# Bidirectional RWKV mixing and grouped-query attention, gated, projected, residual and RMS-normalised

A Trainium2 kernel in Tile, and a series of changes to it. Each change is traced through the code, then its result is given.

The kernel normalises and transposes the input, then streams weight strips through TensorE, splitting each operand into a high and a low part and adding three products in a PSUM tile `acc`. A planner, `Weave`, interleaves these dense steps with the recurrence tasks (`lowrank`, `stage_a`, `tile_task`, `stage_e`) and later with the attention tasks (`q_task`, `unit`), using a virtual clock, priorities and flags such as `B{i}`, `D{i}` and `U{u}`. PE instructions keep the order in which the planner writes them, because `manual_schedule` covers that engine. The other engines are scheduled by the framework, which also inserts all semaphores and hands out the slots of each tag. Gated branch sums then go through the output projection, the residual addition and a final normalisation.

## The inputs

The reference program's inputs, by name, type and shape:

~~~text
x: float32 [1, 512, 2048]
norm_g: float32 [1, 2048]
w_in: float32 [1, 2048, 11008]
shift_mu: float32 [1, 2, 3328]
w0: float32 [1, 2, 1024]
w_up: float32 [1, 2, 64, 1024]
a0: float32 [1, 2, 1024]
a_up: float32 [1, 2, 64, 1024]
k_k: float32 [1, 1024]
k_a: float32 [1, 1024]
r_k: float32 [1, 1024]
gn_w: float32 [1, 1024]
gn_b: float32 [1, 1024]
q_norm_g: float32 [1, 64]
k_norm_g: float32 [1, 64]
w_branch_rwkv: float32 [1, 1024, 2048]
w_branch_attn: float32 [1, 1024, 2048]
w_out: float32 [1, 2048, 2048]
final_norm_g: float32 [2048]
~~~

## The kernel

This version passes the check below.

~~~python
from contextlib import ExitStack, nullcontext
import numpy as np
import concourse.bass as bass
import concourse.tile as tile
from concourse import mybir
F32 = mybir.dt.float32
F32R = mybir.dt.float32r
AF = mybir.ActivationFunctionType
ALU = mybir.AluOpType
AX = mybir.AxisListType
PSUM = bass.MemoryType.PSUM
DRAM = bass.MemoryType.DRAM
T = 512
D = 2048
NKT = 16
C = 64
NC = T // C
NT = 8
NSTRIP = 86
HS = float(np.exp(-0.5))
NORM_EPS = 1e-6
GN_EPS = 64e-5
S_R, S_K, S_V, S_WD, S_AD, S_Z, S_Q, S_KA, S_VA, S_ZA, S_GR, S_GA = 0, 8, 16, 24, 25, 26, 34, 42, 44, 46, 54, 70
P_NG, P_MU0, P_MU1, P_W0, P_A0, P_KK, P_KA, P_RK, P_GW, P_GB, P_QG, P_KG = 0, 16, 42, 68, 84, 100, 108, 116, 124, 132, 140, 141
NPAR = 142
def constants():
    ident = np.eye(128, dtype=np.float32)
    s = np.arange(128)[:, None] % C
    t = np.arange(C)[None, :]
    mk = np.zeros((128, 2, 2, 2, C), np.float32)
    for d in range(2):
        strict = (t > s) if d == 0 else (t < s)
        incl = (t >= s) if d == 0 else (t <= s)
        mk[:, d, 0, 0], mk[:, d, 0, 1] = strict, incl
        mk[:, d, 1, 0], mk[:, d, 1, 1] = incl, strict
    reset = np.ones((128, T), np.float32)
    reset[:, ::C] = 0.0
    half = np.arange(128)[:, None] // C
    hs = (half == np.arange(2)[None, :]).astype(np.float32)
    blk = (half == np.arange(128)[None, :] // C).astype(np.float32)
    j = np.arange(32)[None, :]
    low = (np.arange(128)[:, None] % 32 > j).astype(np.float32)
    one = (np.arange(128)[:, None] % 32 == j).astype(np.float32)
    small = np.concatenate([ident, mk.reshape(128, 512), reset, hs, blk, low, one], axis=1)
    f32 = np.float32
    rows = T // 64
    row = np.repeat(np.arange(rows, dtype=f32), 64)
    col = np.tile(np.arange(64, dtype=f32), rows)
    freqs = (f32(10000.0) ** (-np.arange(0, 32, 2, dtype=f32) / f32(32))).astype(f32)
    ang = np.concatenate([row[:, None] * freqs, col[:, None] * freqs], axis=-1).astype(f32)
    cos, sin = np.cos(ang).astype(f32).T, np.sin(ang).astype(f32).T
    ch = (np.arange(128) % 64) // 2
    sign = np.where(np.arange(128) % 2 == 0, -1.0, 1.0).astype(f32)[:, None]
    rope = np.concatenate([cos[ch], sin[ch] * sign], axis=1)
    return np.ascontiguousarray(small), np.ascontiguousarray(rope)
K_ID, K_MK, K_RST, K_HS, K_BLK, K_LOW, K_ONE = 0, 128, 640, 1152, 1154, 1282, 1314
NCON = 1346
def layout(inputs):
    a = {n: np.asarray(v) for n, v in inputs.items()}
    cols = lambda v: v.reshape(-1, 128).T
    rep = lambda v: np.concatenate([v, v]).reshape(128, 1)
    mu = a["shift_mu"][0]
    par = np.concatenate([
        cols(a["norm_g"][0]), cols(mu[0]), cols(mu[1]),
        cols(a["w0"][0]), cols(a["a0"][0]),
        cols(a["k_k"][0]), cols(a["k_a"][0]), cols(a["r_k"][0]),
        cols(a["gn_w"][0]), cols(a["gn_b"][0]),
        rep(a["q_norm_g"][0]), rep(a["k_norm_g"][0])], axis=1)
    up = np.concatenate([a["w_up"][0], a["a_up"][0]])
    up = np.concatenate([up, up], axis=1)
    up = up.reshape(4, 128, NT, 128).transpose(2, 1, 0, 3)
    strips = lambda w, n: w.reshape(w.shape[0] // 128, 128, n, 128).transpose(2, 1, 0, 3)
    con, rope = constants()
    out = dict(
        x=a["x"][0], par=par, up=up,
        w_in=strips(a["w_in"][0], NSTRIP),
        wbr=strips(a["w_branch_rwkv"][0], 16),
        wba=strips(a["w_branch_attn"][0], 16),
        wo=a["w_out"][0].reshape(16, 128, 4, 512).transpose(2, 1, 0, 3),
        fg=np.broadcast_to(a["final_norm_g"][None], (128, D)),
        con=con, rope=rope)
    return {n: np.ascontiguousarray(v) for n, v in out.items()}
class Weave:
    UNIT = 217
    LAG = 100
    def __init__(self, dense):
        self.t = 0
        self.dense = dense
        self.tasks = []
        self.flags = {}
        self.seq = 0
        self.free = {}
    def after(self, cost, *ops):
        t = self.t + cost
        for eng, dur in ops:
            if eng:
                t = max(t, self.free.get(eng, 0))
                self.free[eng] = t + dur
            t += dur + self.LAG
        return t - self.t - cost
    def flag(self, name, lag=0):
        self.flags[name] = self.t + lag
    def has(self, name):
        return name in self.flags and self.flags[name] <= self.t
    def add(self, prio, gen):
        self.tasks.append([prio, self.seq, self.t, None, gen])
        self.seq += 1
    def run(self, keep=False):
        while self.tasks or (not keep and not self.dense.empty()):
            ready = [k for k in self.tasks if k[2] <= self.t and (k[3] is None or self.has(k[3]))]
            if ready:
                k = min(ready)
                try:
                    cost, wait, need = next(k[4])
                    self.t += cost
                    k[2], k[3] = self.t + wait, need
                except StopIteration:
                    self.tasks.remove(k)
            elif self.dense.step(self):
                self.t += self.UNIT
            else:
                times = [k[2] for k in self.tasks if k[3] is None or k[3] in self.flags]
                times += [self.flags[k[3]] for k in self.tasks if k[3] in self.flags]
                times = [v for v in times if v > self.t]
                assert times, "stuck"
                self.t = min(times)
class Dense:
    AHEAD = 3
    def __init__(self, load, mult):
        self.load, self.mult = load, mult
        self.strips = []
        self.queue = []
        self.pending = None
    def add(self, spec, need=None):
        self.strips.append((need, spec))
    def empty(self):
        return not (self.strips or self.queue or self.pending)
    def _feed(self, weave):
        while len(self.queue) < self.AHEAD:
            if self.pending is None:
                for j, (need, spec) in enumerate(self.strips):
                    if need is None or weave.has(need):
                        del self.strips[j]
                        self.pending = [spec, 0]
                        if "pre" in spec:
                            spec["pre"]()
                        break
                else:
                    return
            spec, q = self.pending
            weave.after(0, ("a", 480), ("v", 600))
            self.queue.append([spec, q, self.load(spec, q), 0])
            self.pending = [spec, q + 1] if q + 1 < spec["nq"] else None
    def step(self, weave):
        self._feed(weave)
        if not self.queue:
            return False
        part = self.queue[0]
        spec, q, w, j = part
        self.mult(spec, q, w, j)
        part[3] += 1
        if part[3] == 12:
            self.queue.pop(0)
            if q + 1 == spec["nq"]:
                spec["done"](spec["acc"])
                if "flag" in spec:
                    weave.flag(spec["flag"], 3000)
        return True
OPT = dict(manual=True, tls=True, sub="dve", subwait=50000, fwait=6000, gn=15000, u1=0, u2=0, c1=700, c2=700, c3=1150, fly=6, scale='pool', prb=5)
def context(nc):
    return tile.TileContext(nc, schedule_with_timeline_sim=OPT["tls"])
def emit(nc, tc, A, out, dbg=None):
    with (tc.manual_schedule(engines={mybir.EngineType.PE}) if OPT["manual"] else nullcontext()):
        emit_all(nc, tc, A, out, dbg)
def emit_all(nc, tc, A, out, dbg):
    ve, ac, po, pe, sp = nc.vector, nc.scalar, nc.gpsimd, nc.tensor, nc.sync
    def f(ap):
        return ap.bitcast(F32)
    def tap(name, ap):
        if dbg is not None and name in dbg:
            sp.dma_start(out=dbg[name], in_=ap)
    top = ExitStack()
    cp = top.enter_context(tc.tile_pool(name="cp", bufs=1))
    big = top.enter_context(tc.tile_pool(name="big", bufs=1))
    wp = top.enter_context(tc.tile_pool(name="wp", bufs=2))
    ps = top.enter_context(tc.tile_pool(name="ps", bufs=2, space=PSUM))
    dr = top.enter_context(tc.tile_pool(name="dr", bufs=1, space=DRAM))
    con = cp.tile([128, NCON], F32, name="con")
    par = cp.tile([128, NPAR], F32, name="par")
    ident = con[:, K_ID:K_ID + 128]
    mk = con[:, K_MK:K_MK + 512].rearrange("p (d e t) -> p d e t", d=2, e=2)
    rst = con[:, K_RST:K_RST + T]
    hs2 = con[:, K_HS:K_HS + 2]
    blk = cp.tile([128, 128], F32R, name="blk")
    der = cp.tile([128, 66], F32, name="der")
    mhalf = cp.tile([128, 16], F32, name="mhalf")
    c0 = der[:, 0:26]
    oka = der[:, 26:34]
    wah = der[:, 34:66]
    pc = lambda i: par[:, i:i + 1]
    ch = lambda ap: ap.rearrange("p (c t) -> p c t", t=C)
    lo_, hi_ = slice(0, 64), slice(64, 128)
    def rsqrt(dst, src, n):
        po.tensor_tensor(out=dst, in0=src, in1=mhalf[:, :n], op=ALU.pow)
    def split(dst_hi, dst_lo, src, eng=None):
        ac.copy(dst_hi, src)
        (eng or ve).tensor_tensor(out=dst_lo, in0=src, in1=f(dst_hi), op=ALU.subtract)
    fsp = dr.tile([NSTRIP - S_Z, 128, T], F32, name="fsp")
    osp = dr.tile([NT, 128, T], F32, name="osp")
    tsp = dr.tile([NT, 128, 4, T], F32, name="tsp")
    hh = big.tile([128, NKT, T], F32R, name="hh", tag="hi")
    hl = big.tile([128, NKT, T], F32R, name="hl", tag="lo")
    def load(spec, q):
        raw = wp.tile([128, 4, 128], F32, tag="raw", name="raw", bufs=4)
        sp.dma_start(out=raw, in_=spec["src"][:, q * 4:(q + 1) * 4, :])
        wh = wp.tile([128, 4, 128], F32R, tag="wh", name="wh", bufs=3)
        wl = wp.tile([128, 4, 128], F32R, tag="wl", name="wl", bufs=3)
        split(wh, wl, raw)
        return wh, wl
    def mult(spec, q, w, jj):
        j, u = jj // 3, jj % 3
        kt = q * 4 + j
        if kt == 0 and u == 0:
            spec["acc"] = ps.tile([128, T], F32, tag="acc", name="acc", bufs=2)
        acc, (xh, xl) = spec["acc"], spec["x"]
        last = kt == spec["nq"] * 4 - 1
        pe.matmul(acc, lhsT=w[1 if u == 2 else 0][:, j, :], rhs=(xl if u == 1 else xh)[:, kt, :],
                  start=(kt == 0 and u == 0), stop=(last and u == 2))
    dense = Dense(load, mult)
    W = Weave(dense)
    def strip(s, done, need=None, flag=None):
        spec = dict(src=A["w_in"][s], nq=4, x=(hh, hl), done=done)
        if flag:
            spec["flag"] = flag
        dense.add(spec, need)
    def shifted(acc, s, dst):
        ac.activation(dst, acc, AF.Copy, scale=c0[:, s:s + 1])
        ve.scalar_tensor_tensor(out=dst[:, 1:T], in0=acc[:, 0:T - 1], scalar=pc(P_MU0 + s), in1=dst[:, 1:T], op0=ALU.mult, op1=ALU.add)
        ve.scalar_tensor_tensor(out=dst[:, 0:T - 1], in0=acc[:, 1:T], scalar=pc(P_MU1 + s), in1=dst[:, 0:T - 1], op0=ALU.mult, op1=ALU.add)
    with tc.tile_pool(name="xp", bufs=1) as xp, tc.tile_pool(name="xps", bufs=3, space=PSUM) as xps:
        xt = []
        for tt in range(4):
            t_ = xp.tile([128, D], F32, name=f"x{tt}")
            sp.dma_start(out=t_, in_=A["x"][tt * 128:(tt + 1) * 128, :])
            xt.append(t_)
            if tt == 0:
                ac.dma_start(out=con, in_=A["con"])
                ac.dma_start(out=par, in_=A["par"])
        po.memset(mhalf, -0.5)
        ac.copy(blk, con[:, K_BLK:K_BLK + 128])
        ve.tensor_tensor(out=c0, in0=par[:, P_MU0:P_MU0 + 26], in1=par[:, P_MU1:P_MU1 + 26], op=ALU.add)
        ve.tensor_scalar(out=c0, in0=c0, scalar1=-1.0, scalar2=1.0, op0=ALU.mult, op1=ALU.add)
        ve.tensor_scalar(out=oka, in0=par[:, P_KA:P_KA + 8], scalar1=-1.0, scalar2=1.0, op0=ALU.mult, op1=ALU.add)
        ve.tensor_scalar(out=wah, in0=par[:, P_W0:P_W0 + 32], scalar1=0.5, scalar2=None, op0=ALU.mult)
        for tt in range(4):
            sq = xp.tile([128, D], F32, name="xsq", tag="xsq", bufs=1)
            ss = xp.tile([128, 2], F32, name=f"ss{tt}")
            ac.activation(sq, xt[tt], AF.Square, accum_out=ss[:, 0:1])
            ve.tensor_scalar(out=ss[:, 0:1], in0=ss[:, 0:1], scalar1=1.0 / D, scalar2=NORM_EPS, op0=ALU.mult, op1=ALU.add)
            rsqrt(ss[:, 1:2], ss[:, 0:1], 1)
            ve.tensor_scalar(out=xt[tt], in0=xt[tt], scalar1=ss[:, 1:2], scalar2=None, op0=ALU.mult)
        for kt in range(NKT):
            pt = xps.tile([128, T], F32, name="xT", tag="xT")
            for tt in range(4):
                pe.transpose(pt[:, tt * 128:(tt + 1) * 128], xt[tt][:, kt * 128:(kt + 1) * 128], ident)
            ac.activation(hh[:, kt, :], pt, AF.Copy, scale=pc(P_NG + kt))
            ve.scalar_tensor_tensor(out=hl[:, kt, :], in0=pt, scalar=pc(P_NG + kt), in1=f(hh[:, kt, :]), op0=ALU.mult, op1=ALU.subtract)
    ra = ExitStack()
    rw = ra.enter_context(tc.tile_pool(name="rw", bufs=1))
    pr_ = ra.enter_context(tc.tile_pool(name="psr", bufs=3, space=PSUM))
    def g_tile(nm):
        return pr_.tile([128, T], F32, tag="g", name=nm, bufs=3)
    def c_tile(nm):
        return pr_.tile([128, T], F32, tag="c", name=nm, bufs=3)
    AL = rw.tile([128, 2, NC, 2, 128], F32, name="AL")
    L2 = rw.tile([128, 2, NC, 2, 128], F32, name="L2")
    XP = rw.tile([128, 2, NC, 128], F32, name="XP")
    LQ = rw.tile([128, NC, 128], F32, name="LQ")
    po.memset(L2, 0.0)
    po.memset(XP, 0.0)
    po.memset(LQ, 0.0)
    L2b = L2.rearrange("p d c e (h t) -> p d c (e h) t", h=2)
    def temp(nm, dt=F32):
        return rw.tile([128, T], dt, name=nm, tag="e", bufs=4)
    st = rw.tile([128, 4, T], F32R, name="st", tag="lb")
    def lowrank_in(base, s):
        def done(acc):
            y = temp("lw")
            shifted(acc, s, y)
            if base == 0:
                ac.activation(y, y, AF.Tanh)
            for d in range(2):
                a0, b0 = (0, 64) if d == 0 else (64, 0)
                ac.copy(st[a0:a0 + 64, base + d], y[a0:a0 + 64])
                ve.tensor_tensor(out=st[b0:b0 + 64, base + d], in0=y[a0:a0 + 64], in1=f(st[a0:a0 + 64, base + d]), op=ALU.subtract)
        return done
    def lowrank():
        yield 0, 0, "ad"
        for i in range(NT):
            ur = rw.tile([128, 4, 128], F32, name="ur", tag="e", bufs=4)
            uh = rw.tile([128, 4, 128], F32R, name="uh", tag="e", bufs=4)
            ul = rw.tile([128, 4, 128], F32R, name="ul", tag="e", bufs=4)
            ac.dma_start(out=ur, in_=A["up"][i])
            split(uh, ul, ur)
            yield 0, 3000, None
            for j in range(4):
                pw = g_tile("pw")
                pe.matmul(pw, lhsT=uh[:, j, :], rhs=st[:, j], start=True, stop=False)
                pe.matmul(pw, lhsT=ul[:, j, :], rhs=st[:, j], start=False, stop=True)
                col = j * 8 + i
                la = temp("la0")
                ac.activation(la, pw, AF.Tanh, scale=0.5, bias=wah[:, col:col + 1])
                ac.dma_start(out=tsp[i, :, j], in_=la)
                yield 432, 600, None
            W.flag(f"low{i}", 3000)
        W.flag("low")
    rkv = {}
    def shift_strip(nm, i, s):
        def done(acc):
            dst = rw.tile([128, T], F32, name=nm, tag=nm)
            rkv[nm, i] = dst
            shifted(acc, s, dst)
        strip(s, done, need=None if i == 0 else f"B{i - 1}", flag=f"{nm}{i}")
    def filler(s):
        def done(acc):
            tg = wp.tile([128, T], F32, tag="tg", name="tg", bufs=2)
            if S_Q <= s < S_ZA:
                ac.copy(tg, acc)
            else:
                ac.activation(tg, acc, AF.Tanh, scale=0.5)
                if s < S_GR:
                    ve.scalar_tensor_tensor(out=tg, in0=tg, scalar=1.0, in1=acc, op0=ALU.add, op1=ALU.mult)
            ac.dma_start(out=fsp[s - S_Z], in_=tg)
        strip(s, done)
    fact = {}
    def stage_a(i):
        for nm in ("k", "r", "v"):
            yield 0, 0, f"{nm}{i}"
        yield 0, 0, f"low{i}"
        if i:
            yield 0, 0, f"B{i - 1}"
        k, r, v = rkv["k", i], rkv["r", i], rkv["v", i]
        la = rw.tile([128, 4, T], F32, name="la")
        sp.dma_start(out=la, in_=tsp[i])
        kk = rw.tile([128, T], F32, name="kk")
        sq = temp("sq")
        ac.activation(sq, k, AF.Square, scale=pc(P_KK + i))
        ac.activation(kk, k, AF.Copy, scale=pc(P_KK + i))
        yield 0, 1500, None
        pss = g_tile("pss")
        for tt in range(4):
            pe.matmul(pss[:, 2 * tt:2 * tt + 2], lhsT=sq[:, tt * 128:(tt + 1) * 128], rhs=hs2, start=True, stop=True)
        rs = rw.tile([128, 16], F32, name="rs")
        ve.tensor_scalar(out=rs[:, 0:8], in0=pss[:, 0:8], scalar1=1e-24, scalar2=None, op0=ALU.max)
        rsqrt(rs[:, 8:16], rs[:, 0:8], 8)
        rb = temp("rb").rearrange("p (t h c) -> p t h c", t=4, h=2)
        ve.tensor_copy(rb, rs[:, 8:16].rearrange("p (t h) -> p t h", h=2).unsqueeze(3).to_broadcast([128, 4, 2, C]))
        ve.tensor_scalar(out=la, in0=la, scalar1=0.5, scalar2=0.5, op0=ALU.mult, op1=ALU.add)
        yield 250, 4500, None
        prb = g_tile("prb")
        for tt in range(4):
            pe.transpose(prb[:, tt * 128:(tt + 1) * 128], rb[:, tt].rearrange("p h c -> p (h c)"), ident)
        ve.tensor_tensor(out=kk, in0=kk, in1=prb, op=ALU.mult)
        ks = rw.tile([128, T], F32, name="ks", bufs=2)
        dirs = []
        BK = rw.tile([128, 2, NC, 128], F32, name="BK", tag="bko")
        PC = rw.tile([128, 2, NC], F32, name="PC", bufs=2)
        for d in range(2):
            sg, a = la[:, d], la[:, 2 + d]
            cs = temp("cs0") if d == 0 else rw.tile([128, T], F32, name="cs1")
            ve.tensor_tensor_scan(cs, rst, sg, 0.0, ALU.mult, ALU.add)
            if d == 0:
                po.tensor_tensor(out=sg, in0=cs, in1=sg, op=ALU.subtract)
                ci, ce = cs, sg
            else:
                ve.tensor_tensor(out=ch(cs), in0=ch(cs)[:, :, C - 1:C].to_broadcast([128, NC, C]), in1=ch(cs), op=ALU.subtract)
                po.tensor_tensor(out=sg, in0=cs, in1=sg, op=ALU.add)
                ci, ce = sg, cs
            ke = ks if d == 0 else temp("ke1")
            ve.tensor_scalar(out=ke, in0=a, scalar1=pc(P_KA + i), scalar2=oka[:, i:i + 1], op0=ALU.mult, op1=ALU.add)
            po.tensor_tensor(out=ke, in0=ke, in1=k, op=ALU.mult)
            po.tensor_tensor(out=a, in0=a, in1=kk, op=ALU.mult)
            e2 = rw.tile([128, T], F32, name=f"e2{d}")
            ac.activation(e2, ci, AF.Exp, scale=-HS)
            ac.activation(ci, ci, AF.Exp, scale=HS)
            ac.activation(ce, ce, AF.Exp, scale=-HS)
            po.tensor_scalar(out=PC[:, d, :].unsqueeze(2), in0=ch(e2)[:, :, C - 1:C] if d == 0 else ch(e2)[:, :, 0:1],
                             scalar1=1.0, scalar2=0.0, op0=ALU.mult, op1=ALU.add)
            for src, s0 in ((a, 0), (ke, 1)):
                for h0 in (0, 64):
                    sl = s0 if h0 == 0 else 1 - s0
                    ve.tensor_tensor(out=BK[h0:h0 + 64, d, :, sl * C:(sl + 1) * C], in0=ch(src)[h0:h0 + 64], in1=ch(ci)[h0:h0 + 64], op=ALU.mult)
            dirs.append((ce, e2))
        po.tensor_tensor(out=ks, in0=ks, in1=ke, op=ALU.add)
        ve.scalar_tensor_tensor(out=ks, in0=r, scalar=pc(P_RK + i), in1=ks, op0=ALU.mult, op1=ALU.mult)
        fact[i] = (kk, ks, dirs, BK, PC)
        W.flag(f"A{i}", 6000)
        yield 428, 0, None
    def tile_task(i):
        yield 0, 0, f"A{i}"
        yield 0, 0, f"D{i - 1}" if i else "low"
        r, v = rkv["r", i], rkv["v", i]
        kk, ks, dirs, BK, PC = fact[i]
        for d in range(2):
            e1, e2 = dirs[d]
            for h0, eo, sl in ((0, 0, 0), (64, 1, 1)):
                ve.scalar_tensor_tensor(out=AL[h0:h0 + 64, d, :, eo, sl * C:(sl + 1) * C], in0=ch(kk)[h0:h0 + 64], scalar=-1.0,
                                        in1=ch(e1)[h0:h0 + 64], op0=ALU.mult, op1=ALU.mult)
            for h0, eo, sl in ((0, 0, 1), (64, 1, 0)):
                (po if d else ve).tensor_tensor(out=AL[h0:h0 + 64, d, :, eo, sl * C:(sl + 1) * C], in0=ch(r)[h0:h0 + 64], in1=ch(e2)[h0:h0 + 64], op=ALU.mult)
        yield 0, OPT['fwait'], None
        LB = rw.tile([128, 2, NC, C], F32, name="LB", tag="lb")
        for c in range(0, NC, 2):
            two = slice(c, c + 2)
            lr = []
            for eo in range(2):
                h0 = 64 * eo
                p_ = g_tile("lr").rearrange("p (d c t) -> p d c t", d=2, c=2)
                for d in range(2):
                    for j in range(2):
                        pe.matmul(p_[:, d, j, :], lhsT=BK[h0:h0 + 64, d, c + j, :], rhs=AL[h0:h0 + 64, d, c + j, eo, :], start=True, stop=True)
                lr.append(p_)
            m2 = lambda rows, eo, c0_, c1_: mk[rows, :, eo, c0_:c1_].unsqueeze(2).to_broadcast([64, 2, 2, c1_ - c0_])
            ac.copy(LB[lo_, :, two, :], lr[0][lo_, :, :, 0:C])
            ve.tensor_tensor(out=AL[hi_, :, two, 0, :], in0=lr[0][hi_], in1=m2(hi_, 0, 0, 128), op=ALU.mult)
            ve.tensor_tensor(out=L2[lo_, :, two, 0, C:128], in0=lr[0][lo_, :, :, C:128], in1=m2(lo_, 0, C, 128), op=ALU.mult)
            ac.copy(LB[hi_, :, two, :], lr[1][hi_, :, :, C:128])
            ve.tensor_tensor(out=AL[lo_, :, two, 1, :], in0=lr[1][lo_], in1=m2(lo_, 1, 0, 128), op=ALU.mult)
            ve.tensor_tensor(out=L2[hi_, :, two, 1, 0:C], in0=lr[1][hi_, :, :, 0:C], in1=m2(hi_, 1, 0, C), op=ALU.mult)
            yield 1720, 1000, None
        pv = g_tile("pv")
        for j in range(4):
            pe.transpose(pv[:, j * 128:(j + 1) * 128], v[:, j * 128:(j + 1) * 128], ident)
        VT = rw.tile([128, 4, 128], F32, name="VT", bufs=1)
        ac.copy(VT, pv.rearrange("p (j c) -> p j c", j=4))
        ch_, cl_ = temp("ch_", F32R), temp("cl_", F32R)
        split(ch_, cl_, ks, po)
        FT = rw.tile([128, 2, NC, 32], F32, name="FT", tag="ft")
        for q in range(4):
            b0 = (q % 2) * 32
            rows = slice(q * 32, q * 32 + 32)
            ve.transpose(FT[rows, 0], LB[rows, 0, :, b0:b0 + 32])
            ve.tensor_copy(FT[rows, 1], LB[rows, 1, :, b0:b0 + 32])
        B = rw.tile([128, 32, 32], F32, name="B")
        ve.transpose(B.rearrange("p t (u x) -> p t u x", u=2), FT.rearrange("p d c t -> p t (d c)").unsqueeze(2).to_broadcast([128, 32, 2, 2 * NC]))
        for q in range(4):
            rows = slice(q * 32, q * 32 + 32)
            ob, e0 = 32 - (q % 2) * 32, (q // 2) * 64
            ve.tensor_copy(LQ[rows, :, e0 + ob:e0 + ob + 32], LB[rows, q % 2, :, ob:ob + 32])
        tm = rw.tile([128, 256], F32, name="tm")
        se = ve if OPT["sub"] == "dve" else po
        for s in range(1, 31):
            n = 31 - s
            tv = tm[:, :n * s].rearrange("p (a b) -> p a b", b=n)
            se.tensor_tensor(out=tv, in0=B[:, 0:s, s:s + 1].to_broadcast([128, s, n]), in1=B[:, s:s + 1, s + 1:32].to_broadcast([128, s, n]), op=ALU.mult)
            se.tensor_tensor(out=B[:, 0:s, s + 1:32], in0=B[:, 0:s, s + 1:32], in1=tv, op=ALU.add)
        RR = rw.tile([128, 2, 2, NC, 32], F32, name="RR", tag="lb")
        Rs, RT = RR[:, 0], RR[:, 1]
        ve.transpose(RR.rearrange("p u d c t -> p t (u d c)"), B)
        wide = lambda ap: ap.unsqueeze(1).to_broadcast([128, 2 * NC, 32])
        Rf = Rs.rearrange("p d c t -> p (d c) t")
        ve.tensor_tensor(out=Rf, in0=Rf, in1=wide(con[:, K_LOW:K_LOW + 32]), op=ALU.mult)
        ve.tensor_tensor(out=Rf, in0=Rf, in1=wide(con[:, K_ONE:K_ONE + 32]), op=ALU.add)
        ve.transpose(RT.rearrange("p d c t -> p (d c t)"), Rs.rearrange("p d c t -> p (d c t)"))
        XX = rw.tile([128, 2, NC, 32], F32, name="XX", tag="ft")
        XA, XB = XX[:, 0], XX[:, 1]
        X, XT = (Rs, RT), (RT, Rs)
        for q in range(4):
            rows = slice(q * 32, q * 32 + 32)
            ve.tensor_copy(XA[rows], X[q % 2][rows, q % 2])
        for q in range(4):
            rows = slice(q * 32, q * 32 + 32)
            ve.tensor_copy(XB[rows], XT[1 - q % 2][rows, 1 - q % 2])
            for d in range(2):
                ac.copy(XP[rows, d, :, q * 32:(q + 1) * 32], XT[d][rows, d])
        for d in range(2):
            for g in range(2):
                tb = g_tile("tb").rearrange("p (c h t) -> p c h t", c=4, h=2)
                for j in range(4):
                    pe.transpose(tb[:, j].rearrange("p h t -> p (h t)"), BK[:, d, 4 * g + j, :], ident)
                ac.copy(L2b[:, d, 4 * g:4 * g + 4, 0:4:3, :], tb)
                yield 428, 700, None
        pcf = g_tile("pcf")
        pe.matmul(pcf, lhsT=blk, rhs=ch_, start=True, stop=False)
        pe.matmul(pcf, lhsT=blk, rhs=cl_, start=False, stop=True)
        ve.tensor_tensor(out=ks, in0=pcf, in1=v, op=ALU.mult)
        W.flag(f"B{i}")
        yield 432, OPT['subwait'], None
        pq = g_tile("pq").rearrange("p (c t) -> p c t", t=32)
        for c in range(NC):
            pe.matmul(pq[:, c, :], lhsT=LQ[:, c, :], rhs=XA[:, c, :], start=True, stop=True)
        for q in range(4):
            rows = slice(q * 32, q * 32 + 32)
            o0 = (q // 2) * 64 + 32 - (q % 2) * 32
            ac.copy(LQ[rows, :, o0:o0 + 32], pq[rows, 0:NC, :])
        yield 450, 1700, None
        px = g_tile("px").rearrange("p (c t) -> p c t", t=32)
        for c in range(NC):
            pe.matmul(px[:, c, :], lhsT=LQ[:, c, :], rhs=XB[:, c, :], start=True, stop=True)
        for q in range(4):
            rows = slice(q * 32, q * 32 + 32)
            o0 = (q // 2) * 64 + 32 - (q % 2) * 32
            ac.copy(XP[rows, q % 2, :, o0:o0 + 32], px[rows, 0:NC, :])
        yield 450, 0, None
        O = rw.tile([128, 2, 2 * NC, C], F32, name="O", tag="lb")
        SV = None
        for n in range(NC):
            cc = (n, NC - 1 - n)
            both = slice(n, 2 * NC - n, 2 * NC - 1 - 2 * n)
            if SV is None:
                SV = rw.tile([128, 2, 2, 2, C], F32, name="SV", bufs=2)
                po.memset(SV[0:64, :, 0, 0, :], 0.0)
                po.memset(SV[64:128, :, 1, 0, :], 0.0)
            for d in range(2):
                rv = (cc[d] % 2) * 64
                for eo, v0 in ((0, 64), (1, 0)):
                    src = VT[rv:rv + 64, cc[d] // 2, eo * C:(eo + 1) * C]
                    po.tensor_scalar(out=SV[v0:v0 + 64, d, eo], in0=src.unsqueeze(1).to_broadcast([64, 2, C]),
                                     scalar1=1.0, scalar2=0.0, op0=ALU.mult, op1=ALU.add)
            pa = c_tile("pa").rearrange("p (d e x) -> p d e x", d=2, e=4)
            for d in range(2):
                for eo in range(2):
                    pe.matmul(pa[:, d, eo, :], lhsT=AL[:, d, cc[d], eo, :], rhs=SV[:, d, eo, 0, :], start=True, stop=True)
            a0s = rw.tile([128, 2, C], F32, name="a0s", bufs=2)
            ac.copy(a0s[0:64], pa[0:64, :, 0, :])
            ac.copy(a0s[64:128], pa[64:128, :, 1, :])
            ac.copy(O[64:128, 0, both, :], pa[64:128, :, 0, :])
            ac.copy(O[0:64, 0, both, :], pa[0:64, :, 1, :])
            sd = rw.tile([128, 2, 2, C], F32, name="sd", bufs=2)
            if n < NC - 1:
                for d in range(2):
                    for eo in range(2):
                        h = slice(64 * eo, 64 * eo + 64)
                        po.tensor_scalar(out=sd[h, d, eo, :], in0=SV[h, d, eo, 0, :], scalar1=PC[h, d, cc[d]:cc[d] + 1], scalar2=0.0, op0=ALU.mult, op1=ALU.add)
            yield 450, OPT['c1'], None
            pu = c_tile("pu").rearrange("p (d x) -> p d x", d=8)
            for d in range(2):
                pe.matmul(pu[:, d, :], lhsT=XP[:, d, cc[d], :], rhs=a0s[:, d, :], start=True, stop=True)
            ac.copy(SV[0:64, :, 0, 1, :], pu[0:64, 0:2, :])
            ac.copy(SV[64:128, :, 1, 1, :], pu[64:128, 0:2, :])
            yield 225, OPT['c2'], None
            px2 = c_tile("px2").rearrange("p (d e x) -> p d e x", d=2, e=4)
            for d in range(2):
                for eo in range(2):
                    pe.matmul(px2[:, d, eo, :], lhsT=L2[:, d, cc[d], eo, :], rhs=SV[:, d, eo, 1, :], start=True, stop=True)
            if n < NC - 1:
                SN = rw.tile([128, 2, 2, 2, C], F32, name="SV", bufs=2)
                for d in range(2):
                    for eo in range(2):
                        h = slice(64 * eo, 64 * eo + 64)
                        ve.scalar_tensor_tensor(out=SN[h, d, eo, 0, :], in0=px2[h, d, eo, :], scalar=PC[h, d, cc[d]:cc[d] + 1], in1=sd[h, d, eo, :], op0=ALU.mult, op1=ALU.add)
                SV = SN
            ac.copy(O[64:128, 1, both, :], px2[64:128, :, 0, :])
            ac.copy(O[0:64, 1, both, :], px2[0:64, :, 1, :])
            if n < NC - 1:
                yield 450, OPT['c3'], None
        ve.tensor_tensor(out=O[:, 0], in0=O[:, 0], in1=O[:, 1], op=ALU.add)
        ow = ch(temp("ow"))
        ve.tensor_tensor(out=ow, in0=O[:, 0, 0:NC, :], in1=O[:, 0, NC:2 * NC, :], op=ALU.add)
        W.flag(f"D{i}")
        W.add(2, stage_e(i, ow, ks))
        yield 450, 0, None
    def stage_e(i, ow, ks):
        s8 = rw.tile([128, 32], F32, name="s8")
        ve.tensor_reduce(out=s8[:, 0:8], in_=ow, axis=AX.X, op=ALU.add)
        ve.tensor_scalar(out=s8[:, 8:16], in0=s8[:, 0:8], scalar1=-1.0 / C, scalar2=None, op0=ALU.mult)
        ve.tensor_tensor(out=ow, in0=ow, in1=s8[:, 8:16].unsqueeze(2).to_broadcast([128, NC, C]), op=ALU.add)
        os_ = ch(temp("os_"))
        ac.activation(os_, ow, AF.Square)
        ve.tensor_reduce(out=s8[:, 16:24], in_=os_, axis=AX.X, op=ALU.add)
        ve.tensor_scalar(out=s8[:, 16:24], in0=s8[:, 16:24], scalar1=1.0 / C, scalar2=GN_EPS, op0=ALU.mult, op1=ALU.add)
        rsqrt(s8[:, 24:32], s8[:, 16:24], 8)
        ve.tensor_tensor(out=ow, in0=ow, in1=s8[:, 24:32].unsqueeze(2).to_broadcast([128, NC, C]), op=ALU.mult)
        gc = temp("gc")
        yield 0, OPT['gn'], None
        for g in range(2):
            pg = g_tile("pg").rearrange("p (c e t) -> p c e t", c=4, e=2)
            for j in range(4):
                pe.transpose(pg[0:64, j].rearrange("p e t -> p (e t)"), ow[:, 4 * g + j, :], ident)
            for eo, h0 in ((1, 0), (0, 64)):
                ac.copy(ch(gc)[h0:h0 + 64, 4 * g:4 * g + 4, :], pg[0:64, :, eo, :])
            yield 428, 0, None
        sz = rw.tile([128, T], F32, name="sz", tag="sz")
        sp.dma_start(out=sz, in_=fsp[i])
        ve.scalar_tensor_tensor(out=gc, in0=gc, scalar=pc(P_GW + i), in1=ks, op0=ALU.mult, op1=ALU.add)
        ve.scalar_tensor_tensor(out=gc, in0=gc, scalar=pc(P_GB + i), in1=sz, op0=ALU.add, op1=ALU.mult)
        po.dma_start(out=osp[i], in_=gc)
        tap(f"og{i}", gc)
    strip(S_WD, lowrank_in(0, S_WD), flag="wd")
    strip(S_AD, lowrank_in(2, S_AD), flag="ad")
    for i in range(NT):
        for nm, s in (("k", S_K), ("r", S_R), ("v", S_V)):
            shift_strip(nm, i, s + i)
    for s in [S_Z + j for j in range(8)] + [S_KA, S_KA + 1, S_VA, S_VA + 1] + [S_Q + j for j in range(8)] + [S_ZA + j for j in range(8)] + [S_GR + j for j in range(32)]:
        filler(s)
    W.add(4, lowrank())
    for i in range(NT):
        W.add(3, stage_a(i))
        W.add(0, tile_task(i))
    W.run(keep=True)
    ra.close()
    oap = top.enter_context(tc.tile_pool(name="oap", bufs=1))
    oah = oap.tile([128, NT, T], F32R, name="oah")
    oal = oap.tile([128, NT, T], F32R, name="oal")
    aa = ExitStack()
    at = aa.enter_context(tc.tile_pool(name="at", bufs=1))
    pa_ = aa.enter_context(tc.tile_pool(name="psa", bufs=2, space=PSUM))
    rope = at.tile([128, 2, T], F32, name="rope")
    sp.dma_start(out=rope, in_=A["rope"].rearrange("p (u t) -> p u t", u=2))
    KH = at.tile([128, 4, T], F32R, name="KH")
    KL = at.tile([128, 4, T], F32R, name="KL")
    VS = at.tile([128, 4, 4, 2, C], F32R, name="VS")
    swap = [j ^ 1 for j in range(32)]
    def p_tile(nm, tag):
        return pa_.tile([128, T], F32, tag=tag, name=nm, bufs=2)
    def reload(s):
        t_ = at.tile([128, T], F32, name="re", tag="re", bufs=4)
        sp.dma_start(out=t_, in_=fsp[s - S_Z])
        return t_
    def head_square(x):
        sq = at.tile([128, T], F32, name="hsq", tag="hsq", bufs=2)
        ac.activation(sq, x, AF.Square)
        return sq
    def head_rsqrt(sq, nm):
        pss = p_tile("hss", "pt")
        for tt in range(4):
            pe.matmul(pss[:, 2 * tt:2 * tt + 2], lhsT=sq[:, tt * 128:(tt + 1) * 128], rhs=hs2, start=True, stop=True)
        rs = at.tile([128, 16], F32, name=nm, bufs=2)
        ve.tensor_scalar(out=rs[:, 0:8], in0=pss[:, 0:8], scalar1=1.0 / C, scalar2=NORM_EPS, op0=ALU.mult, op1=ALU.add)
        rsqrt(rs[:, 8:16], rs[:, 0:8], 8)
        return rs[:, 8:16]
    def rotate(x):
        sw = at.tile([128, T], F32, name="sw", tag="sw", bufs=2)
        ve.stream_shuffle(sw, x, swap)
        po.tensor_tensor(out=sw, in0=sw, in1=rope[:, 1], op=ALU.mult)
        ve.tensor_tensor(out=x, in0=x, in1=rope[:, 0], op=ALU.mult)
        ve.tensor_tensor(out=x, in0=x, in1=sw, op=ALU.add)
    def k_task(j):
        acc = reload(S_KA + j)
        sq = head_square(acc)
        kx = at.tile([128, T], F32, name="kx", tag="qx", bufs=2)
        ac.activation(kx, acc, AF.Copy, scale=pc(P_KG))
        yield 0, 3500, None
        rs = head_rsqrt(sq, "krs")
        rb = at.tile([128, 4, 2, C], F32, name="krb", tag="hsq", bufs=2)
        ve.tensor_copy(rb, rs.rearrange("p (t h) -> p t h", h=2).unsqueeze(3).to_broadcast([128, 4, 2, C]))
        yield 250, 4000, None
        prb = p_tile("kprb", "pt")
        for tt in range(4):
            pe.transpose(prb[:, tt * 128:(tt + 1) * 128], rb[:, tt].rearrange("p h c -> p (h c)"), ident)
        ve.tensor_tensor(out=kx, in0=kx, in1=prb, op=ALU.mult)
        rotate(kx)
        for e in range(2):
            h, n, m = 2 * j + e, slice(64 * e, 64 * e + 64), slice(64 - 64 * e, 128 - 64 * e)
            ac.copy(KH[n, h], kx[n])
            ac.copy(KH[m, h], kx[n])
            ve.tensor_tensor(out=KL[n, h], in0=kx[n], in1=f(KH[n, h]), op=ALU.subtract)
            ve.tensor_tensor(out=KL[m, h], in0=kx[n], in1=f(KH[n, h]), op=ALU.subtract)
        W.flag(f"K{j}", 6000)
        yield 428, 0, None
    def v_task(j):
        vx = reload(S_VA + j)
        yield 0, 3500, None
        pv = p_tile("avT", "pt")
        for kt in range(4):
            pe.transpose(pv[:, kt * 128:(kt + 1) * 128], vx[:, kt * 128:(kt + 1) * 128], ident)
        pv = pv.rearrange("p (k h c) -> p h k c", k=4, h=2)
        for e in range(2):
            ac.copy(VS[:, 2 * j + e, :, 0, :], pv[:, e])
            ve.tensor_tensor(out=VS[:, 2 * j + e, :, 1, :], in0=pv[:, e], in1=f(VS[:, 2 * j + e, :, 0, :]), op=ALU.subtract)
        yield 428, 0, None
    Qs, heads = {}, {}
    def q_task(i):
        yield 0, 0, f"U{8 * (i - 1) - 1}" if i >= 2 else "KV"
        acc = reload(S_Q + i)
        sq = head_square(acc)
        qx = at.tile([128, T], F32, name="qx", tag="qx", bufs=2)
        ac.activation(qx, acc, AF.Copy, scale=pc(P_QG))
        rotate(qx)
        QQ = []
        for e in range(2):
            n, m = slice(64 * e, 64 * e + 64), slice(64 - 64 * e, 128 - 64 * e)
            Q = at.tile([128, T], F32R, name="Q", bufs=4)
            ac.copy(Q[n], qx[n])
            ve.tensor_tensor(out=Q[m], in0=qx[n], in1=f(Q[n]), op=ALU.subtract)
            QQ.append(Q)
        yield 0, 3500, None
        rs = head_rsqrt(sq, "qrs")
        qs = at.tile([128, 16], F32, name="qs", bufs=2)
        ve.tensor_scalar(out=qs[:, 0:8], in0=rs, scalar1=C ** -0.5, scalar2=None, op0=ALU.mult)
        ve.tensor_scalar(out=qs[:, 8:16], in0=rs, scalar1=-(C ** -0.5), scalar2=None, op0=ALU.mult)
        Qs[i] = (QQ, qs, at.tile([128, T], F32, name="oa", bufs=2))
        W.flag(f"Q{i}", 5000)
        yield 250, 0, None
    def unit(u):
        i, e, tt = u // 8, u // 4 % 2, u % 4
        kv = (2 * i + e) // 4
        yield 0, 0, f"Q{i}"
        yield 0, 0, f"K{kv // 2}"
        if u >= OPT["fly"]:
            yield 0, 0, f"U{u - OPT['fly']}"
        QQ, qs, oa = Qs[i]
        Q = QQ[e]
        n = slice(64 * e, 64 * e + 64)
        tok = slice(tt * 128, (tt + 1) * 128)
        sc = p_tile("sc", "sc")
        pe.matmul(sc, lhsT=Q[:, tok], rhs=KH[:, kv], start=True, stop=False)
        pe.matmul(sc, lhsT=Q[:, tok], rhs=KL[:, kv], start=False, stop=True)
        st_ = at.tile([128, 4], F32, name="st_", bufs=6)
        ve.tensor_reduce(out=st_[:, 0:1], in_=sc, axis=AX.X, op=ALU.max)
        ve.tensor_tensor(out=st_[:, 1:2], in0=st_[:, 0:1], in1=qs[:, 8 + 2 * tt + e:9 + 2 * tt + e], op=ALU.mult)
        pr = at.tile([128, T], F32, name="pr", bufs=OPT["prb"])
        ac.activation(pr, sc, AF.Exp, scale=qs[:, 2 * tt + e:2 * tt + e + 1], bias=st_[:, 1:2], accum_out=st_[:, 2:3])
        ve.reciprocal(st_[:, 3:4], st_[:, 2:3])
        if OPT["scale"] == "pool":
            po.tensor_scalar(out=pr, in0=pr, scalar1=st_[:, 3:4], scalar2=0.0, op0=ALU.mult, op1=ALU.add)
        else:
            ve.tensor_scalar(out=pr, in0=pr, scalar1=st_[:, 3:4], scalar2=None, op0=ALU.mult)
        yield 432, W.after(432, ("v", 670), ("a", 760), ("v", 80), ("p", 800)) + OPT["u1"], None
        if u >= 2:
            yield 0, 0, f"U{u - 2}"
        pt = p_tile("pT", "pt")
        for kt in range(4):
            pe.transpose(pt[:, kt * 128:(kt + 1) * 128], pr[:, kt * 128:(kt + 1) * 128], ident)
        ph = at.tile([128, T], F32R, name="ph", bufs=2)
        pl = at.tile([128, T], F32R, name="pl", bufs=2)
        split(ph, pl, pt)
        yield 428, W.after(428, ("a", 480), ("v", 600)) + OPT["u2"], None
        if tt == 0:
            heads[i, e] = p_tile("po", "po")
        pout = heads[i, e]
        for w_, p_ in ((0, ph), (1, pl)):
            for kt in range(4):
                pe.matmul(pout[:, tok], lhsT=VS[:, kv, kt].rearrange("p u c -> p (u c)"), rhs=p_[:, kt * 128:(kt + 1) * 128],
                          start=(w_ == 0 and kt == 0), stop=(w_ == 1 and kt == 3))
        if tt == 3:
            ov = at.tile([64, T], F32, name="ov", bufs=1)
            ac.copy(ov, pout[64:128])
            ve.tensor_tensor(out=oa[n], in0=pout[0:64], in1=ov, op=ALU.add)
            if e == 1:
                sz = reload(S_ZA + i)
                po.tensor_tensor(out=oa, in0=oa, in1=sz, op=ALU.mult)
                split(oah[:, i], oal[:, i], oa)
                tap(f"oa{i}", oa)
                if i == NT - 1:
                    W.flag("oa", 6000)
        W.flag(f"U{u}")
        yield 432, 0, None
    def kv_task():
        for j in range(2):
            yield from k_task(j)
            yield from v_task(j)
        W.flag("KV")
    W.add(0, kv_task())
    for i in range(NT):
        W.add(3, q_task(i))
    for u in range(64):
        W.add(10 + u, unit(u))
    W.run(keep=True)
    aa.close()
    br = aa.enter_context(tc.tile_pool(name="br", bufs=1))
    oq = br.tile([128, 2 * NT, T], F32R, name="oq")
    sa = br.tile([128, NKT, T], F32, name="sa")
    for i in range(NT):
        og = br.tile([128, T], F32, name="og", bufs=2)
        po.dma_start(out=og, in_=osp[i])
        split(oq[:, i], oq[:, NT + i], og, po)
    mm, gates = [], {}
    def share(d, src, x, s, last):
        def pre():
            t_ = br.tile([128, T], F32, name="tgm", bufs=3)
            po.dma_start(out=t_, in_=fsp[s - S_Z + d])
            gates[s, d] = t_
        def done(acc):
            tg = gates[s, d]
            if last and not mm:
                mm.append(big.tile([128, NKT, T], F32R, name="mh", tag="hi"))
                mm.append(big.tile([128, NKT, T], F32R, name="ml", tag="lo"))
            if not last:
                ve.scalar_tensor_tensor(out=sa[:, d], in0=tg, scalar=1.0, in1=acc, op0=ALU.add, op1=ALU.mult)
            else:
                ve.scalar_tensor_tensor(out=tg, in0=tg, scalar=1.0, in1=acc, op0=ALU.add, op1=ALU.mult)
                po.tensor_tensor(out=tg, in0=tg, in1=sa[:, d], op=ALU.add)
                split(mm[0][:, d], mm[1][:, d], tg)
                tap(f"m{d}", tg)
        dense.add(dict(src=src[d], nq=2, x=x, done=done, pre=pre))
    for d in range(NKT):
        share(d, A["wba"], (oah, oal), S_GA, False)
    for d in range(NKT):
        share(d, A["wbr"], (oq[:, 0:NT], oq[:, NT:2 * NT]), S_GR, True)
    W.run()
    aa.close()
    mh, ml = mm
    with tc.tile_pool(name="fo", bufs=1) as fo, tc.tile_pool(name="psf", bufs=6, space=PSUM) as pf:
        fg = fo.tile([128, D], F32, name="fg")
        sp.dma_start(out=fg, in_=A["fg"])
        res = [fo.tile([128, D], F32, name=f"res{tt}") for tt in range(4)]
        sqs = fo.tile([128, 4, 8], F32, name="sqs")
        for tt in range(4):
            sp.dma_start(out=res[tt], in_=A["x"][tt * 128:(tt + 1) * 128, :])
        for e in range(4):
            new = lambda: pf.tile([128, T], F32, tag="of", name="of", bufs=6)
            old = lambda: ps.tile([128, T], F32, tag="acc", name="acc", bufs=2)
            accs = [new(), new(), new(), new()] if e % 2 == 0 else [new(), new(), old(), old()]
            for dt in range(NKT):
                raw = wp.tile([128, 4, 128], F32, name="raw", tag="raw", bufs=4)
                rawf = raw.rearrange("p a b -> p (a b)")
                sp.dma_start(out=rawf, in_=A["wo"][e, :, dt, :])
                wh = wp.tile([128, 4, 128], F32R, tag="wh", name="wh", bufs=3)
                wl = wp.tile([128, 4, 128], F32R, tag="wl", name="wl", bufs=3)
                split(wh, wl, raw)
                whf, wlf = wh.rearrange("p a b -> p (a b)"), wl.rearrange("p a b -> p (a b)")
                for tt in range(4):
                    tok = slice(tt * 128, (tt + 1) * 128)
                    pe.matmul(accs[tt], lhsT=mh[:, dt, tok], rhs=whf, start=(dt == 0), stop=False)
                    pe.matmul(accs[tt], lhsT=mh[:, dt, tok], rhs=wlf, start=False, stop=False)
                    pe.matmul(accs[tt], lhsT=ml[:, dt, tok], rhs=whf, start=False, stop=(dt == NKT - 1))
            for tt in range(4):
                part = res[tt][:, e * 512:(e + 1) * 512]
                ve.scalar_tensor_tensor(out=part, in0=accs[tt], scalar=0.25, in1=part, op0=ALU.mult, op1=ALU.add)
                jk = fo.tile([128, T], F32, name="junk", bufs=2)
                ac.activation(jk, part, AF.Square, accum_out=sqs[:, tt, e:e + 1])
        for tt in range(4):
            s_ = sqs[:, tt]
            ve.tensor_reduce(out=s_[:, 4:5], in_=s_[:, 0:4], axis=AX.X, op=ALU.add)
            ve.tensor_scalar(out=s_[:, 5:6], in0=s_[:, 4:5], scalar1=1.0 / D, scalar2=NORM_EPS, op0=ALU.mult, op1=ALU.add)
            rsqrt(s_[:, 6:7], s_[:, 5:6], 1)
            ve.scalar_tensor_tensor(out=res[tt], in0=res[tt], scalar=s_[:, 6:7], in1=fg, op0=ALU.mult, op1=ALU.mult)
            sp.dma_start(out=out[tt * 128:(tt + 1) * 128, :], in_=res[tt])
    top.close()
def kernel(**inputs):
    import concourse.bacc as bacc
    from concourse.bass_utils import run_bass_kernel_spmd
    arrays = layout(inputs)
    nc = bacc.Bacc("TRN2", target_bir_lowering=False, num_devices=1)
    feed, A = {}, {}
    for n, v in arrays.items():
        feed[f"in_{n}_dram"] = v
        A[n] = nc.dram_tensor(f"in_{n}_dram", v.shape, mybir.dt.from_np(v.dtype), kind="ExternalInput").ap()
    out = nc.dram_tensor("out_0_dram", (T, D), F32, kind="ExternalOutput").ap()
    with context(nc) as tc:
        emit(nc, tc, A, out)
    r = run_bass_kernel_spmd(nc, [feed], core_ids=[0])
    return r.results[0]["out_0_dram"].reshape(1, T, D)
~~~

## The check

Each version is built for the chip and then run in the instruction-level simulator with its race detector on. The run must end, and the outputs must be finite and agree with the reference within bounds. A version can fail by a data race (a PSUM bank conflict among them), a semaphore race, a deadlock, NaN or inf, wrong values, a read of memory that it has not written, or a refusal by the build. The simulator fills memory that was never written with NaN and refuses most reads of bytes that still belong to an earlier tile. Tile gives a tile its slot at its first write; tiles of one tag take their slots in the order in which the code first writes them, while other ready work may be reordered; a deadlock over slots is found when the kernel is built.

## Change 1, to the kernel above

~~~diff
--- before.py
+++ after.py
@@ -553,7 +553,7 @@
             ac.copy(O[64:128, 1, both, :], px2[64:128, :, 0, :])
             ac.copy(O[0:64, 1, both, :], px2[0:64, :, 1, :])
             if n < NC - 1:
-                yield 450, OPT['c3'], None
+                yield 450, 950, None
         ve.tensor_tensor(out=O[:, 0], in0=O[:, 0], in1=O[:, 1], op=ALU.add)
         ow = ch(temp("ow"))
         ve.tensor_tensor(out=ow, in0=O[:, 0, 0:NC, :], in1=O[:, 0, NC:2 * NC, :], op=ALU.add)
@@ -572,7 +572,7 @@
         rsqrt(s8[:, 24:32], s8[:, 16:24], 8)
         ve.tensor_tensor(out=ow, in0=ow, in1=s8[:, 24:32].unsqueeze(2).to_broadcast([128, NC, C]), op=ALU.mult)
         gc = temp("gc")
-        yield 0, OPT['gn'], None
+        yield 0, 8500, None
         for g in range(2):
             pg = g_tile("pg").rearrange("p (c e t) -> p c e t", c=4, e=2)
             for j in range(4):
@@ -697,8 +697,8 @@
         kv = (2 * i + e) // 4
         yield 0, 0, f"Q{i}"
         yield 0, 0, f"K{kv // 2}"
-        if u >= OPT["fly"]:
-            yield 0, 0, f"U{u - OPT['fly']}"
+        if u >= 3:
+            yield 0, 0, f"U{u - 3}"
         QQ, qs, oa = Qs[i]
         Q = QQ[e]
         n = slice(64 * e, 64 * e + 64)
@@ -706,26 +706,21 @@
         sc = p_tile("sc", "sc")
         pe.matmul(sc, lhsT=Q[:, tok], rhs=KH[:, kv], start=True, stop=False)
         pe.matmul(sc, lhsT=Q[:, tok], rhs=KL[:, kv], start=False, stop=True)
-        st_ = at.tile([128, 4], F32, name="st_", bufs=6)
+        st_ = at.tile([128, 4], F32, name="st_", bufs=4)
         ve.tensor_reduce(out=st_[:, 0:1], in_=sc, axis=AX.X, op=ALU.max)
         ve.tensor_tensor(out=st_[:, 1:2], in0=st_[:, 0:1], in1=qs[:, 8 + 2 * tt + e:9 + 2 * tt + e], op=ALU.mult)
-        pr = at.tile([128, T], F32, name="pr", bufs=OPT["prb"])
+        pr = at.tile([128, T], F32, name="pr", bufs=3)
         ac.activation(pr, sc, AF.Exp, scale=qs[:, 2 * tt + e:2 * tt + e + 1], bias=st_[:, 1:2], accum_out=st_[:, 2:3])
         ve.reciprocal(st_[:, 3:4], st_[:, 2:3])
-        if OPT["scale"] == "pool":
-            po.tensor_scalar(out=pr, in0=pr, scalar1=st_[:, 3:4], scalar2=0.0, op0=ALU.mult, op1=ALU.add)
-        else:
-            ve.tensor_scalar(out=pr, in0=pr, scalar1=st_[:, 3:4], scalar2=None, op0=ALU.mult)
-        yield 432, W.after(432, ("v", 670), ("a", 760), ("v", 80), ("p", 800)) + OPT["u1"], None
-        if u >= 2:
-            yield 0, 0, f"U{u - 2}"
+        ve.tensor_scalar(out=pr, in0=pr, scalar1=st_[:, 3:4], scalar2=None, op0=ALU.mult)
+        yield 432, 2600, None
         pt = p_tile("pT", "pt")
         for kt in range(4):
             pe.transpose(pt[:, kt * 128:(kt + 1) * 128], pr[:, kt * 128:(kt + 1) * 128], ident)
         ph = at.tile([128, T], F32R, name="ph", bufs=2)
         pl = at.tile([128, T], F32R, name="pl", bufs=2)
         split(ph, pl, pt)
-        yield 428, W.after(428, ("a", 480), ("v", 600)) + OPT["u2"], None
+        yield 428, 1300, None
         if tt == 0:
             heads[i, e] = p_tile("po", "po")
         pout = heads[i, e]
~~~

The change limits `unit` to three in flight with fewer `pr` and `st_` buffers, scales `pr` on the vector engine, fixes several waits and drops the `U{u - 2}` wait. Two things are to be checked: whether the PE order lets `pr`, `pT`, `ph` and `pl` slots be released before later units need them, and whether the shorter waits leave the tag `e` and `g` slots free of circular waits.

The new wait on `U{u - 3}` keeps at most three units between their scores and their `pout` matmuls. Two of them fit in `ph` and `pl`; a third holds one of the two `pt` slots, which leaves one for `hss`. Unit u takes `pr` from unit u - 3, whose transposes precede that unit's `pout` matmuls and so the scores of u. Four `st_` buffers cover three units. No slot waits on later PE work.

Tag `e` is first written in the order `sq`, `rb`, `cs0`, `ke1` of tile i + 1, then `ow`, `os_`, `gc` of tile i, then `ch_`, `cl_` of i + 1. `pss` and `prb` free the first two; the `BK` products and the addition of `ke` into `ks` free the next two, and the `bko` slot was freed by the `tb` transposes before `B{i}`. `ow` is freed by the `pg` transposes, due 8500 after the scan, ahead of `pv` at 6000 + 4 x 2720 and of `pcf`.

Each `pg` or `lr` tile of tag `g` is emptied by ScalarE or VectorE into `gc`, `LB`, `AL` or `L2`, none of which needs later PE work. The 950 leaves `pa`, `pu`, `px2` in sequence, so no circle forms.

Verdict: it passes the check.

Result: the version passed the check.

## Change 2, to the kernel above

~~~diff
--- before.py
+++ after.py
@@ -485,7 +485,7 @@
         pe.matmul(pcf, lhsT=blk, rhs=cl_, start=False, stop=True)
         ve.tensor_tensor(out=ks, in0=pcf, in1=v, op=ALU.mult)
         W.flag(f"B{i}")
-        yield 432, OPT['subwait'], None
+        yield 432, OPT.get("subwait", 34000), None
         pq = g_tile("pq").rearrange("p (c t) -> p c t", t=32)
         for c in range(NC):
             pe.matmul(pq[:, c, :], lhsT=LQ[:, c, :], rhs=XA[:, c, :], start=True, stop=True)
@@ -502,7 +502,7 @@
             o0 = (q // 2) * 64 + 32 - (q % 2) * 32
             ac.copy(XP[rows, q % 2, :, o0:o0 + 32], px[rows, 0:NC, :])
         yield 450, 0, None
-        O = rw.tile([128, 2, 2 * NC, C], F32, name="O", tag="lb")
+        O = rw.tile([128, 2, 2 * NC, C], F32, name="O", tag="bko")
         SV = None
         for n in range(NC):
             cc = (n, NC - 1 - n)
@@ -532,7 +532,7 @@
                     for eo in range(2):
                         h = slice(64 * eo, 64 * eo + 64)
                         po.tensor_scalar(out=sd[h, d, eo, :], in0=SV[h, d, eo, 0, :], scalar1=PC[h, d, cc[d]:cc[d] + 1], scalar2=0.0, op0=ALU.mult, op1=ALU.add)
-            yield 450, OPT['c1'], None
+            yield 450, 500, None
             pu = c_tile("pu").rearrange("p (d x) -> p d x", d=8)
             for d in range(2):
                 pe.matmul(pu[:, d, :], lhsT=XP[:, d, cc[d], :], rhs=a0s[:, d, :], start=True, stop=True)
~~~

The change moves `O` from tag `lb` to tag `bko`, which `BK` uses, reads `subwait` through `get`, and shortens the wait before `pu`. Two things are to be checked: whether `O` and the `BK` of the next tile take the single `bko` slot in an order that lets each be released, and whether the `pu` matmuls still read `a0s` only after its copies.

`OPT` still holds `subwait=50000`, so `get` returns 50000, and `stage_a(1)` starts inside that wait after `B0`. Stepping `run`, `B0` comes after 378 dense steps: 54 filler steps remain, then 144 for k, r and v of tile 1. The lag of 3000 and the costs and waits 1500, 250 and 4500 follow. `BK` of tile 1 is written 52561 after `B0`; `O` of tile 0 is first written at 53439. With `bufs=1`, `BK` takes the `bko` slot first.

That `BK` is read by the `lr` and `tb` instructions of `tile_task(1)`, which are written only after `D0`. So `O` of tile 0 has no slot, and its copies cannot read `pa` and `px2`. `pa` and `px2` of n = 0 and `pa` of n = 1 fill the three `c` slots. The `pu` of n = 1 waits for one, and PE, in written order, stops there, ahead of the `lr` matmuls and `tb` transposes that would free `BK`. The circle is closed.

The wait of 500 moves only the planner's clock; semaphores still order `pu` behind the `a0s` copies.

Verdict: it deadlocks.

Result: the version deadlocked.

~~~text
DeadlockException: Deadlock detected!
Tile la_2963 (needed by I-2964, InstDMACopy from kernel.py::344) is waiting for a slot of tag 'la' (without tag= or offset=, a tile's tag is its name) of pool 'rw' (bufs=1); all of that tag's slots are held by la_1736.
Tile sz_3706 (needed by I-3707, InstDMACopy from kernel.py::584) is waiting for a slot of tag 'sz' (without tag= or offset=, a tile's tag is its name) of pool 'rw' (bufs=1); all of that tag's slots are held by sz_2466.
Tile O_1860 (needed by I-1876, InstTensorCopy from kernel.py::527) is waiting for a slot of tag 'bko' of pool 'rw' (bufs=1); all of that tag's slots are held by BK_1811.
[cut]
~~~

## Change 3, to the kernel above

~~~diff
--- before.py
+++ after.py
@@ -224,8 +224,9 @@
             spec["acc"] = ps.tile([128, T], F32, tag="acc", name="acc", bufs=2)
         acc, (xh, xl) = spec["acc"], spec["x"]
         last = kt == spec["nq"] * 4 - 1
-        pe.matmul(acc, lhsT=w[1 if u == 2 else 0][:, j, :], rhs=(xl if u == 1 else xh)[:, kt, :],
-                  start=(kt == 0 and u == 0), stop=(last and u == 2))
+        pe.matmul(acc, lhsT=w[0][:, j, :], rhs=xh[:, kt, :], start=(kt == 0), stop=False)
+        pe.matmul(acc, lhsT=w[0][:, j, :], rhs=xl[:, kt, :], start=False, stop=False)
+        pe.matmul(acc, lhsT=w[1][:, j, :], rhs=xh[:, kt, :], start=False, stop=last)
     dense = Dense(load, mult)
     W = Weave(dense)
     def strip(s, done, need=None, flag=None):
@@ -282,7 +283,7 @@
     L2b = L2.rearrange("p d c e (h t) -> p d c (e h) t", h=2)
     def temp(nm, dt=F32):
         return rw.tile([128, T], dt, name=nm, tag="e", bufs=4)
-    st = rw.tile([128, 4, T], F32R, name="st", tag="lb")
+    st = rw.tile([128, 4, T], F32R, name="st", tag="bko")
     def lowrank_in(base, s):
         def done(acc):
             y = temp("lw")
@@ -339,7 +340,7 @@
         yield 0, 0, f"low{i}"
         if i:
             yield 0, 0, f"B{i - 1}"
-        k, r, v = rkv["k", i], rkv["r", i], rkv["v", i]
+        k, r = rkv["k", i], rkv["r", i]
         la = rw.tile([128, 4, T], F32, name="la")
         sp.dma_start(out=la, in_=tsp[i])
         kk = rw.tile([128, T], F32, name="kk")
~~~

The change makes `mult` issue three matmuls per call, moves `st` from tag `lb` to tag `bko`, and drops an unused `v` lookup from `stage_a`. Two things are to be checked: whether each product enters `acc` exactly once given the calls `step` makes and the decoding of `jj`, and whether `lowrank` can finish its reads of `st` without waiting on work that needs `BK` in the `bko` slot.

`step` still passes jj from 0 to 11 and pops at 12, and `j, u = jj // 3, jj % 3` remains, so every j is visited three times and each visit issues all three products. Each `kt` above 0 enters `acc` three times; `kt == 0` counts once, because `start` overwrites at every visit. This fault would appear only when the program runs; the build stops earlier.

`st` is read by every `pw` group of `lowrank`, through i = 7. Stepping `run`, the last segment of `stage_a(0)` falls after `lowrank` has written `ur`, `uh`, `ul` for i = 6 and before that group's first `pw`. `BK` of tile 0 now waits for `st` in the single `bko` slot. `cs0` and `ke1` stay live until the `BK` products read them, so with `uh` and `ul` they fill the four `e` slots.

The first `la0` of i = 6 then has no slot. The `pw` tiles of j = 0, 1, 2 stay unread and fill the three `g` slots; the `pw` of j = 3 waits, and PE stops there. `uh` and `ul` need that matmul, and `st` needs it and all of i = 7: the circle is closed.

Verdict: it deadlocks.

Result: the version deadlocked.

~~~text
DeadlockException: Deadlock detected!
Tile la_2914 (needed by I-2915, InstDMACopy from kernel.py::345) is waiting for a slot of tag 'la' (without tag= or offset=, a tile's tag is its name) of pool 'rw' (bufs=1); all of that tag's slots are held by la_1349.
Tile BK_1469 (needed by I-1484, InstTensorTensor from kernel.py::393) is waiting for a slot of tag 'bko' of pool 'rw' (bufs=1); all of that tag's slots are held by st_254.
Tile wh_1592 (needed by I-1594, InstTensorCopy from kernel.py::206) is waiting for a slot of tag 'wh' (without tag= or offset=, a tile's tag is its name) of pool 'wp' (bufs=3); all of that tag's slots are held by wh_1342, wh_1431, wh_1522.
[cut]
~~~
